# Transformer block with sparse and differential attention, gating and a feed-forward layer

A Trainium2 kernel in Tile, and a series of changes to it. Each change is traced through the code, then its result is given.

The kernel normalises `x`, transposes it into `hT` as high and low float32r parts, and forms each projection from the three matmul products listed in `PASS`. An indexer scores the keys, `topk_gen` turns the scores into `bias`, and Q, K, V and the gates go to DRAM scratch. The attention loop then runs 32 differential units followed by 64 sparse units as a software pipeline: step `i` runs every stage whose lag `l` satisfies unit index = `i - l`, sorted by its position in `u.f`. `finish_T` writes each head into a chunk of `oT`, and `branch` multiplies the four chunks by a branch weight, first for the differential heads and later for the sparse heads. The merged result goes through `w_out` and the feed-forward layer; semaphores are generated from dependencies recorded in the order in which the code writes the instructions.

## The inputs

The reference program's inputs, by name, type and shape:

~~~text
x: float32 [1, 1024, 1024]
positions: int32 [1, 1024]
norm_mix_g: float32 [1, 1024]
w_in: float32 [1, 1024, 5416]
idx_k_norm_g: float32 [1, 32]
idx_k_norm_b: float32 [1, 32]
diff_lambda_q1: float32 [1, 64]
diff_lambda_k1: float32 [1, 64]
diff_lambda_q2: float32 [1, 64]
diff_lambda_k2: float32 [1, 64]
diff_subln_g: float32 [1, 128]
gate_b: float32 [1, 2048]
w_branch_dsa: float32 [1, 512, 1024]
w_branch_diff: float32 [1, 512, 1024]
w_out: float32 [1, 1024, 1024]
norm_ffn_g: float32 [1, 1024]
w_ffn_in: float32 [1, 1024, 5632]
w_ffn_out: float32 [1, 2816, 1024]
norm_final_g: float32 [1024]
~~~

## The kernel

This version passes the check below.

~~~python
import math
from contextlib import ExitStack
import concourse.bass as bass
import concourse.tile as tile
from concourse import mybir
from concourse._compat import with_exitstack
F32 = mybir.dt.float32
F32R = mybir.dt.float32r
BF = mybir.dt.bfloat16
I32 = mybir.dt.int32
AF = mybir.ActivationFunctionType
OP = mybir.AluOpType
AX = mybir.AxisListType
PSUM = bass.MemoryType.PSUM
DRAM = bass.MemoryType.DRAM
P = 128
S = 1024
D = 1024
NT = S // P
KC = D // P
F = 2816
NF = F // P
N_TOP = 256
LAM_INIT = 0.8 - 0.6 * math.exp(-0.3 * 0)
EPS = 1e-6
SUB_EPS = 1e-5
NEG = -1e30
FILL = -3.4028235e38
GONE = -3.3e38
FREQ = [1.0, 0.1939227432012558, 0.03760603070259094, 0.007292664609849453,
        0.0014142135623842478, 0.00027424818836152554, 5.3182957344688475e-05,
        1.0313385246263351e-05]
def _pi_parts():
    v, parts = 2.0 * math.pi, []
    for _ in range(4):
        e = math.floor(math.log2(v)) - 7
        p = math.floor(v / 2.0 ** e) * 2.0 ** e
        parts.append(p)
        v -= p
    return parts
@with_exitstack
def block_kernel(ctx, tc, x, pos, g_mix, w_qk, w_v, q_scale, w_idx, w_gate, ikg, ikb, lams, sub_g, gate_b,
                 w_bdsa, w_bdiff, w_out, g_ffn, w_ffi, w_ffo, g_fin, out):
    nc = tc.nc
    V, A, G, T = nc.vector, nc.scalar, nc.gpsimd, nc.tensor
    const = ctx.enter_context(tc.tile_pool(name="const", bufs=1))
    dram = ctx.enter_context(tc.tile_pool(name="scratch", bufs=1, space=DRAM))
    ps = ctx.enter_context(tc.tile_pool(name="ps", bufs=2, space=PSUM))
    small = ctx.enter_context(tc.tile_pool(name="small", bufs=10))
    def mm_bank():
        return ps.tile([P, 512], F32, name="mm")
    def tr_bank():
        return ps.tile([P, 4, P], F32, name="tr")
    def big_bank():
        return ps.tile([P, 2, 512], F32, name="big")
    ident = const.tile([P, P], F32, name="ident")
    identb = const.tile([P, P], BF, name="identb")
    caus = const.tile([P, P], F32, name="caus")
    causb = const.tile([P, P], BF, name="causb")
    zero = const.tile([P, P], F32, name="zero")
    G.memset(zero, 0.0)
    G.memset(ident, 1.0)
    G.affine_select(ident, ident, pattern=[[-1, P]], compare_op=OP.is_equal, fill=0.0, base=0,
                    channel_multiplier=1)
    G.affine_select(caus, zero, pattern=[[-1, P]], compare_op=OP.is_ge, fill=NEG, base=0,
                    channel_multiplier=1)
    V.tensor_copy(identb, ident)
    V.tensor_copy(causb, caus)
    def column(src, n, name):
        t = const.tile([P, n], F32, name=name)
        nc.sync.dma_start(t, src)
        return t
    def row(src, n, name, pool=const):
        t = pool.tile([P, n], F32, name=name)
        nc.sync.dma_start(t, bass.AP(tensor=src.tensor, offset=src.offset, ap=[[0, P], [1, n]]))
        return t
    nhalf = const.tile([P, NT], F32, name="nhalf")
    G.memset(nhalf, -0.5)
    def rsqrt(dst, ssq, n, eps):
        k = ssq.shape[-1]
        v = small.tile([P, NT], F32, name="rs_v")
        V.tensor_scalar(v[:, :k], ssq, 1.0 / n, eps, op0=OP.mult, op1=OP.add)
        G.tensor_tensor(dst, v[:, :k], nhalf[:, :k], op=OP.pow)
    def split(hi, lo, src, lo_eng):
        A.activation(hi, src, AF.Copy)
        lo_eng.tensor_sub(lo, src, hi.bitcast(F32))
    qk_hi = [dram.tile([64, 16, S], F32, name=f"qkh{g}") for g in range(2)]
    qk_lo = [dram.tile([64, 16, S], F32, name=f"qkl{g}") for g in range(2)]
    v_dr = [dram.tile([NT, P, 512], F32, name=f"vdr{g}") for g in range(2)]
    gate_dr = [dram.tile([P, S], F32, name=f"gdr{c}") for c in range(16)]
    mb_dr = [dram.tile([P, S], F32, name=f"mbdr{c}") for c in range(KC)]
    PASS = ((0, 0), (1, 0), (0, 1))
    class Weights:
        def __init__(self, pool, raw, n, tag=""):
            self.pool, self.raw, self.n, self.tag = pool, raw, n, tag
        def get(self, src, lo_eng=G, tag="", n=None):
            w = src.shape[-1]
            raw = self.pool.tile([P, 1024], F32, name="raw", bufs=self.raw)
            nc.sync.dma_start(raw[:, :w], src)
            hi = self.pool.tile([P, 1024], F32R, name="whi" + tag, bufs=n or self.n)
            lo = self.pool.tile([P, 1024], F32R, name="wlo" + tag, bufs=n or self.n)
            split(hi[:, :w], lo[:, :w], raw[:, :w], lo_eng)
            return hi, lo
    def norm(pool, xt, grow, **kw):
        h = pool.tile([P, D], F32, **(kw or {"name": "h"}))
        sq = small.tile([P, 1], F32, name="ssq")
        A.activation(h, xt, AF.Square, accum_out=sq)
        r = small.tile([P, 1], F32, name="rstd")
        rsqrt(r, sq, D, EPS)
        V.scalar_tensor_tensor(h, xt, r, grow, op0=OP.mult, op1=OP.mult)
        return h
    def to_T(h, hi, lo):
        for q in range(2):
            pt = tr_bank()
            for j in range(4):
                k = q * 4 + j
                T.transpose(pt[:, j, :], h[:, k * P:(k + 1) * P], ident)
            split(hi[:, q * 4:q * 4 + 4, :], lo[:, q * 4:q * 4 + 4, :], pt, V)
    def halves(i):
        ext = (i + 1) * P
        return (1, ext) if ext <= 512 else (2, ext // 2)
    ph = ExitStack()
    bs = ExitStack()
    bp = bs.enter_context(tc.tile_pool(name="bias", bufs=1, side="right"))
    bias = [bp.tile([P, (i + 1) * P], BF, name=f"bias{i}") for i in range(NT)]
    for i in range(2):
        if i:
            G.memset(bias[i][:, :i * P], 0.0)
        V.tensor_copy(bias[i][:, i * P:], caus)
    hp = ph.enter_context(tc.tile_pool(name="hT", bufs=1))
    hT = [hp.tile([P, KC, S], F32R, name="hT_hi"), hp.tile([P, KC, S], F32R, name="hT_lo")]
    kst_p = ph.enter_context(tc.tile_pool(name="work", bufs=1))
    work = {i: kst_p.tile([P, (i + 1) * P], F32, name=f"score{i}") for i in range(2, NT)}
    wp1 = ph.enter_context(tc.tile_pool(name="w1", bufs=1))
    W = Weights(wp1, 2, 4)
    def rope(eng, pool, xv, tabs, half, **kw):
        x1, x2 = xv[..., 0:half], xv[..., half:2 * half]
        shp = list(x1.shape)
        a = pool.tile([shp[0], 2] + shp[1:], F32, name="rope_a", **kw)
        b = pool.tile([shp[0], 2] + shp[1:], F32, name="rope_b", **kw)
        eng.tensor_mul(a[:, 0], x1, tabs[0])
        eng.tensor_mul(a[:, 1], x2, tabs[1])
        eng.tensor_mul(b[:, 0], x2, tabs[2])
        eng.tensor_mul(b[:, 1], x1, tabs[3])
        eng.tensor_add(x1, a[:, 0], b[:, 0])
        eng.tensor_add(x2, a[:, 1], b[:, 1])
    late = ExitStack()
    ip = late.enter_context(tc.tile_pool(name="idx", bufs=2))
    kst = ip.tile([P, S], F32R, name="kst", bufs=1)
    IX = ip.tile([P, NT, 296], F32, name="ix", bufs=1)
    def idx_proj(t):
        pt = mm_bank()
        n = 0
        for k in range(KC):
            for a, b in PASS:
                T.matmul(pt[:, :296], lhsT=hT[a][:, k, t * P:(t + 1) * P],
                         rhs=wi[k // 2][b][:, (k % 2) * 296:(k % 2) * 296 + 296],
                         start=n == 0, stop=n == 23)
                n += 1
        A.activation(IX[:, t, :], pt[:, :296], AF.Copy)
    def idx_keys(rp):
        kx = IX[:, :, 256:288]
        bc = [P, NT, 32]
        mu = small.tile([P, NT], F32, name="mu")
        V.tensor_reduce(mu, kx, axis=AX.X, op=OP.add)
        V.tensor_scalar(mu, mu, 1.0 / 32, None, op0=OP.mult)
        V.tensor_sub(kx, kx, mu[:, :, None].to_broadcast(bc))
        kj = sp.tile([P, 512], F32, name="xx", bufs=4)[:, :256].rearrange("p (t d) -> p t d", t=NT)
        V.tensor_mul(kj, kx, kx)
        kvar = small.tile([P, NT], F32, name="kvar")
        V.tensor_reduce(kvar, kj, axis=AX.X, op=OP.add)
        kr = small.tile([P, NT], F32, name="krs")
        rsqrt(kr, kvar, 32, EPS)
        V.tensor_mul(kx, kx, kr[:, :, None].to_broadcast(bc))
        V.tensor_mul(kx, kx, kg[:, None, :].to_broadcast(bc))
        V.tensor_add(kx, kx, kb[:, None, :].to_broadcast(bc))
        tabs = [tb[:, :, j:j + 1, :].to_broadcast([P, NT, 9, 4]) for tb in (csI, snI) for j in range(2)]
        rope(V, rp, IX[:, :, 0:288].rearrange("p t (m d) -> p t m d", d=32), tabs, 4)
        V.tensor_scalar(IX[:, :, 288:296], IX[:, :, 288:296], 1.0 / 16, None, op0=OP.mult)
    def idx_kT(g):
        k4 = ip.tile([P, 4, 4, 32], F32, name="q4", bufs=1)
        A.activation(k4, IX[:, 4 * g:4 * g + 4, None, 256:288].to_broadcast([P, 4, 4, 32]), AF.Copy)
        tr = tr_bank()
        for j in range(4):
            T.transpose(tr[:, j, :], k4[:, j].rearrange("p a b -> p (a b)"), ident)
        ksl = kst[:, g * 512:(g + 1) * 512]
        tf = tr.rearrange("p a b -> p (a b)")
        A.activation(ksl, tf, AF.Copy)
        for q0 in (32, 96):
            V.tensor_sub(ksl[q0:q0 + 32], tf[q0:q0 + 32], ksl[q0:q0 + 32].bitcast(F32))
    ready = {"t": 1}
    def logits_gen():
        for t in range(2, NT):
            ext = (t + 1) * P
            ix = IX[:, t, :]
            qst = ip.tile([P, 8, P], F32R, name="qst")
            for g in range(2):
                q4 = ip.tile([P, 4, 4, 32], F32, name="q4", bufs=1)
                A.activation(q4, ix[:, g * P:(g + 1) * P].rearrange("p (h d) -> p h d", h=4)
                             [:, :, None, :].to_broadcast([P, 4, 4, 32]), AF.Copy)
                tr = tr_bank()
                for j in range(4):
                    T.transpose(tr[:, j, :], q4[:, j].rearrange("p a b -> p (a b)"), ident)
                A.activation(qst[:, 4 * g:4 * g + 4, :], tr, AF.Copy)
                V.tensor_sub(qst[64:128, 4 * g:4 * g + 4, :], tr[64:128],
                             qst[64:128, 4 * g:4 * g + 4, :].bitcast(F32))
            nh, w = halves(t)
            for h in range(8):
                lg = big_bank()
                for u in range(nh):
                    T.matmul(lg[:, u, :w], lhsT=qst[:, h, :], rhs=kst[:, u * w:(u + 1) * w],
                             start=True, stop=True)
                rl = ip.tile([P, S], F32, name="rl")
                rv = rl[:, :ext]
                A.activation(rv.rearrange("p (u w) -> p u w", u=nh), lg[:, :nh, :w], AF.Relu)
                wh = ix[:, 288 + h:289 + h]
                if h == 0:
                    V.tensor_scalar(work[t], rv, wh, None, op0=OP.mult)
                else:
                    V.scalar_tensor_tensor(work[t], rv, wh, work[t], op0=OP.mult, op1=OP.add)
                if h == 7:
                    G.affine_select(work[t][:, t * P:], work[t][:, t * P:], pattern=[[-1, P]],
                                    compare_op=OP.is_ge, fill=FILL, base=0, channel_multiplier=1)
                    ready["t"] = t
                yield ext * 1.3e-3 + 0.06
    def topk_gen():
        for t in range(2, NT):
            while ready["t"] < t:
                yield None
            ext = (t + 1) * P
            for _ in range(N_TOP // 8):
                m8 = small.tile([P, 8], F32, name="m8")
                V.max(m8, work[t])
                V.match_replace(work[t], m8, work[t], GONE)
                yield ext * 2.35e-3
            V.tensor_scalar(bias[t], work[t], GONE, NEG, op0=OP.not_equal, op1=OP.mult)
            yield ext * 1.2e-3
    lg_it, tk_it = logits_gen(), topk_gen()
    debt = {"us": 0.0}
    def pump(us, lg):
        debt["us"] += us
        for _ in range(lg):
            c = next(lg_it, None)
            if c is None:
                break
            debt["us"] -= c
        while debt["us"] > 0:
            c = next(tk_it, None)
            if c is None:
                debt["us"] = 0.0
                break
            debt["us"] -= c
    with tc.tile_pool(name="xin", bufs=2) as xp:
        xts = {}
        def load_x(i):
            xts[i] = xp.tile([P, D], F32, name="xt")
            nc.sync.dma_start(xts[i], x[i * P:(i + 1) * P, :])
        load_x(0)
        grow = row(g_mix, D, "grow", xp)
        load_x(1)
        hs = {0: norm(xp, xts[0], grow)}
        wi = [W.get(w_idx[j], V if j % 2 else G) for j in range(4)]
        for i in range(NT + 1):
            if i + 2 < NT:
                load_x(i + 2)
            if i + 1 < NT:
                hs[i + 1] = norm(xp, xts[i + 1], grow)
            if i < NT:
                to_T(hs.pop(i), hT[0][:, :, i * P:(i + 1) * P], hT[1][:, :, i * P:(i + 1) * P])
            if 0 <= i - 1 < NT:
                idx_proj(i - 1)
        posi = const.tile([P, NT], I32, name="posi")
        nc.sync.dma_start(posi, pos)
        gb = column(gate_b, 16, "gb")
        sg = column(sub_g, 1, "sg")
        V.tensor_scalar(sg, sg, 1.0 - LAM_INIT, None, op0=OP.mult)
        qs = column(q_scale, 1, "qs")
        kg = row(ikg, 32, "kg")
        kb = row(ikb, 32, "kb")
        lam_t = row(lams, 256, "lam_t")
    posf = const.tile([P, NT], F32, name="posf")
    V.tensor_copy(posf, posi)
    sp = late.enter_context(tc.tile_pool(name="stage", bufs=2))
    tabT = [sp.tile([P, S], F32, name=f"tab{j}", bufs=1) for j in range(2)]
    csI = const.tile([P, NT, 2, 4], F32, name="csI")
    snI = const.tile([P, NT, 2, 4], F32, name="snI")
    MAGIC = 1.5 * 2.0 ** 23
    with tc.tile_pool(name="rope", bufs=1, side="right") as rp:
        ang = rp.tile([P, NT, 8], F32, name="ang")
        kk = rp.tile([P, NT, 8], F32, name="kk")
        kh = rp.tile([P, NT, 8], F32, name="kh")
        sn = rp.tile([P, NT, 8], F32, name="sn")
        cs = rp.tile([P, NT, 8], F32, name="cs")
        for f in range(8):
            V.tensor_scalar(ang[:, :, f], posf, FREQ[f], None, op0=OP.mult)
        V.tensor_scalar(kk, ang, 1.0 / (2.0 * math.pi), None, op0=OP.mult)
        V.tensor_scalar(kk, kk, MAGIC, None, op0=OP.add)
        V.tensor_scalar(kk, kk, -MAGIC, None, op0=OP.add)
        V.tensor_scalar(kh, kk, 4096.0 * MAGIC, None, op0=OP.add)
        V.tensor_scalar(kh, kh, -4096.0 * MAGIC, None, op0=OP.add)
        V.tensor_sub(kk, kk, kh)
        for c in _pi_parts():
            V.scalar_tensor_tensor(ang, kh, -c, ang, op0=OP.mult, op1=OP.add)
            V.scalar_tensor_tensor(ang, kk, -c, ang, op0=OP.mult, op1=OP.add)
        V.tensor_scalar(ang, ang, 3.1415925, -3.1415925, op0=OP.min, op1=OP.max)
        A.activation(sn, ang, AF.Sin)
        A.activation(cs, ang, AF.Abs)
        V.tensor_scalar(cs, cs, -1.0, math.pi / 2, op0=OP.mult, op1=OP.add)
        A.activation(cs, cs, AF.Sin)
        for j in range(2):
            V.tensor_copy(csI[:, :, j, :], cs[:, :, 0:8:2])
            V.tensor_scalar(snI[:, :, j, :], sn[:, :, 0:8:2], 2.0 * j - 1.0, None, op0=OP.mult)
        for j, src in enumerate((cs, sn)):
            for g in range(2):
                wide = sp.tile([P, 512], F32, name="xx", bufs=4).rearrange("p (t a b) -> p t a b", t=4, a=8)
                V.tensor_copy(wide, src[:, 4 * g:4 * g + 4, :, None].to_broadcast([P, 4, 8, 16]))
                tr = tr_bank()
                for i in range(4):
                    T.transpose(tr[:, i, :], wide[:, i].rearrange("p a b -> p (a b)"), ident)
                A.activation(tabT[j][:, g * 512:(g + 1) * 512], tr.rearrange("p a b -> p (a b)"), AF.Copy)
        idx_keys(rp)
    nlam = const.tile([P, 1], F32, name="nlam")
    lsc = const.tile([P, 2, 64], F32, name="lsc")
    lsm = const.tile([P, 2], F32, name="lsm")
    lv = lam_t.rearrange("p (a b c) -> p a b c", a=2, b=2)
    V.tensor_mul(lsc, lv[:, :, 0, :], lv[:, :, 1, :])
    V.tensor_reduce(lsm, lsc, axis=AX.X, op=OP.add)
    A.activation(lsm, lsm, AF.Exp)
    V.tensor_sub(nlam, lsm[:, 1:2], lsm[:, 0:1])
    V.tensor_scalar(nlam, nlam, -LAM_INIT, None, op0=OP.add)
    srcs = []
    for br in range(2):
        srcs += [w_qk[br, c] for c in range(8)]
    srcs += [w_v[g, j] for g in range(4) for j in range(2)] + [w_gate[c] for c in range(16)]
    wt = {}
    def fetch(n):
        if n < len(srcs) and n not in wt:
            wt[n] = W.get(srcs[n])
    def chunk_mm(dst, w, u):
        n = 0
        for k in range(KC):
            for a, b in PASS:
                T.matmul(dst, lhsT=w[b][:, k * P:(k + 1) * P], rhs=hT[a][:, k, u * 512:(u + 1) * 512],
                         start=n == 0, stop=n == 23)
                n += 1
    def store(br, c, u, hi, lo):
        for t, dr in ((hi, qk_hi), (lo, qk_lo)):
            nc.sync.dma_start(dr[br].rearrange("d m s -> (d m) s")[c * P:(c + 1) * P, u * 512:(u + 1) * 512],
                              t.bitcast(F32))
    def st_tiles():
        return sp.tile([P, 512], F32R, name="st_hi", bufs=3), sp.tile([P, 512], F32R, name="st_lo", bufs=3)
    fetch(0)
    fetch(1)
    extra = [lambda: idx_kT(0), lambda: idx_kT(1)]
    def fill(us):
        if extra:
            extra.pop(0)()
        else:
            pump(us, 2)
    for br in range(2):
        w0 = 8 * br
        for u in range(2):
            fetch(w0 + 2 + u)
            xx = []
            for c in range(2):
                pt = mm_bank()
                chunk_mm(pt, wt[w0 + c], u)
                xx.append(sp.tile([P, 512], F32, name="xx", bufs=4))
                A.activation(xx[c], pt, AF.Copy, scale=qs[:, 0:1])
                fill(4.4)
            ct, st = (tb[:, u * 512:(u + 1) * 512] for tb in tabT)
            ra = sp.tile([P, 512], F32, name="ra", bufs=1)
            rb = sp.tile([P, 512], F32, name="rb", bufs=1)
            G.tensor_mul(ra, xx[0], ct)
            G.tensor_mul(rb, xx[1], st)
            G.tensor_sub(ra, ra, rb)
            G.tensor_mul(xx[1], xx[1], ct)
            G.tensor_mul(xx[0], xx[0], st)
            G.tensor_add(xx[1], xx[1], xx[0])
            for c, o in enumerate((ra, xx[1])):
                hi, lo = st_tiles()
                split(hi, lo, o, V)
                store(br, c, u, hi, lo)
        for c in range(2, 8):
            fetch(w0 + c + 2)
            for u in range(2):
                pt = mm_bank()
                chunk_mm(pt, wt[w0 + c], u)
                hi, lo = st_tiles()
                A.activation(hi, pt, AF.Copy, scale=qs[:, 0:1])
                V.scalar_tensor_tensor(lo, pt, qs[:, 0:1], hi.bitcast(F32), op0=OP.mult, op1=OP.subtract)
                store(br, c, u, hi, lo)
                fill(4.4)
    for g in range(4):
        w0 = 16 + 2 * g
        for s in range(4):
            if s % 2 == 0:
                fetch(w0 + 2 + s // 2)
            pt = mm_bank().rearrange("p (a b) -> p a b", a=2)
            for tt in range(2):
                t = 2 * s + tt
                n = 0
                for k in range(KC):
                    for a, b in PASS:
                        T.matmul(pt[:, tt, :], lhsT=hT[a][:, k, t * P:(t + 1) * P],
                                 rhs=wt[w0 + k // 4][b][:, (k % 4) * 256:(k % 4) * 256 + 256],
                                 start=n == 0, stop=n == 23)
                        n += 1
            xe = sp.tile([P, 512], F32, name="xx", bufs=4).rearrange("p (a b) -> p a b", a=2)
            A.activation(xe, pt, AF.Copy)
            nc.sync.dma_start(v_dr[g // 2][2 * s:2 * s + 2].rearrange("c p d -> p c d")
                              [:, :, g % 2 * 256:(g % 2 + 1) * 256], xe)
            fill(5.0)
    pump(0.0, 100)
    late.close()
    sp = ph.enter_context(tc.tile_pool(name="gst", bufs=2))
    stk = bs.enter_context(tc.tile_pool(name="stk", bufs=4, side="right"))
    def load_map(br, m):
        q = stk.tile([P, S], F32R, name="qs")
        kh_ = stk.tile([P, S], F32R, name="khs")
        kl_ = stk.tile([P, S], F32R, name="kls")
        for j in range(2):
            rows = slice(j * 64, j * 64 + 64)
            nc.sync.dma_start(q[rows].bitcast(F32), (qk_lo if j else qk_hi)[br][:, m, :])
            nc.sync.dma_start(kh_[rows].bitcast(F32), qk_hi[br][:, 8 + m, :])
            nc.sync.dma_start(kl_[rows].bitcast(F32), qk_lo[br][:, 8 + m, :])
        return q, kh_, kl_
    def load_v(br, pr):
        v = stk.tile([P, NT, P], F32, name="vt", bufs=2)
        nc.sync.dma_start(v, v_dr[br].rearrange("c p d -> p c d")[:, :, pr * P:(pr + 1) * P])
        return v
    maps, vals = {}, {}
    def load_head(br, h):
        if (br, h) in vals or h >= 4:
            return
        for m in range(2):
            maps[br, 2 * h + m] = load_map(br, 2 * h + m)
        vals[br, h] = load_v(br, h)
    load_head(0, 0)
    for c in range(16):
        fetch(24 + c + 2)
        gt = big_bank()
        for u in range(2):
            chunk_mm(gt[:, u, :], wt[24 + c], u)
        ge = sp.tile([P, S], F32, name="ge")
        A.activation(ge, gt.rearrange("p a b -> p (a b)"), AF.Sigmoid, bias=gb[:, c:c + 1])
        nc.sync.dma_start(gate_dr[c], ge)
        pump(10.2, 0)
    pump(1000.0, 0)
    ph.close()
    at = ExitStack()
    W2 = Weights(at.enter_context(tc.tile_pool(name="w2", bufs=1)), 2, 4)
    op_ = at.enter_context(tc.tile_pool(name="oT", bufs=1))
    oT = [op_.tile([P, 4, S], F32R, name="oT_hi"), op_.tile([P, 4, S], F32R, name="oT_lo")]
    at1 = ExitStack()
    ap_ = at1.enter_context(tc.tile_pool(name="att", bufs=2))
    ORDER = (7, 0, 6, 1, 5, 2, 4, 3)
    def scores(mp, t, causal):
        q, kh_, kl_ = mp
        nh, w = halves(t)
        n = max(w, 256)
        sp_ = big_bank()
        for u in range(nh):
            for j, kk_ in enumerate((kh_, kl_)):
                last = j == 1 and not (causal and u == nh - 1)
                T.matmul(sp_[:, u, :n], lhsT=q[:, t * P:(t + 1) * P], rhs=kk_[:, u * w:u * w + n],
                         start=j == 0, stop=last)
        if causal:
            T.matmul(sp_[:, nh - 1, w - P:w], lhsT=identb, rhs=causb, start=False, stop=True)
        return sp_[:, :nh, :w], nh
    def transposed(pm, t, on_act):
        at_ = ap_.tile([P, NT, P], F32, name="pT", bufs=2)
        for c0 in range(0, t + 1, 4):
            n = min(4, t + 1 - c0)
            tr = tr_bank()
            for c in range(n):
                T.transpose(tr[:, c, :], pm[:, (c0 + c) * P:(c0 + c + 1) * P], ident)
            if c0 in on_act:
                A.activation(at_[:, c0:c0 + n, :], tr[:, :n, :], AF.Copy)
            else:
                V.tensor_copy(at_[:, c0:c0 + n, :], tr[:, :n, :])
        return at_
    def pv(at_, t, v):
        o = mm_bank()
        for c in range(t + 1):
            T.matmul(o[:, :P], lhsT=at_[:, c, :], rhs=v[:, c, :], start=c == 0, stop=c == t)
        return o
    def finish_T(o_rows, chunk, scale):
        for half in range(2):
            tr = tr_bank()
            for j in range(4):
                T.transpose(tr[:, j, :], o_rows[:, half * 4 + j, :], ident)
            tf = tr.rearrange("p a b -> p (a b)")
            hi, lo = (o[:, chunk, half * 512:half * 512 + 512] for o in oT)
            if scale is None:
                split(hi, lo, tf, V)
            else:
                A.activation(hi, tf, AF.Copy, scale=scale)
                V.scalar_tensor_tensor(lo, tf, scale, hi.bitcast(F32), op0=OP.mult, op1=OP.subtract)
    def branch(wb, c):
        bt = big_bank()
        n = 0
        for k in range(4):
            for a, b in PASS:
                for u in range(2):
                    T.matmul(bt[:, u, :], lhsT=wb[k][b][:, c * P:(c + 1) * P],
                             rhs=oT[a][:, k, u * 512:(u + 1) * 512], start=n == 0, stop=n == 11)
                n += 1
        return bt.rearrange("p a b -> p (a b)")
    class Unit:
        pass
    rows_of = {}
    def rows_tile(key):
        if key not in rows_of:
            rows_of[key] = ap_.tile([P, NT, P], F32, name="oh")
        return rows_of[key]
    def diff_Q(u, m):
        sv, nh = scores(maps[0, 2 * u.h + m], u.t, True)
        mx = small.tile([P, 1], F32, name="mx")
        V.tensor_reduce(mx, sv, axis=AX.XY, op=OP.max, negate=True)
        pm = ap_.tile([P, S], F32, name=f"pm{m}", bufs=3 - m)
        sm = small.tile([P, 1], F32, name="sm")
        A.activation(pm[:, :u.ext].rearrange("p (u w) -> p u w", u=nh), sv, AF.Exp, bias=mx,
                     accum_out=sm)
        u.pm.append(pm)
        u.sm.append(sm)
    def diff_A0(u):
        u.pm, u.sm = [], []
        diff_Q(u, 0)
    def diff_A1(u):
        diff_Q(u, 1)
    def diff_X(u):
        u.rc = small.tile([P, 1], F32, name="rc")
        V.reciprocal(u.rc, u.sm[0])
        cf = small.tile([P, 1], F32, name="cf")
        V.reciprocal(cf, u.sm[1])
        V.scalar_tensor_tensor(cf, u.sm[0], nlam, cf, op0=OP.mult, op1=OP.mult)
        p0, p1 = u.pm[0][:, :u.ext], u.pm[1][:, :u.ext]
        V.scalar_tensor_tensor(p0, p1, cf, p0, op0=OP.mult, op1=OP.add)
    def diff_B(u):
        u.pT = transposed(u.pm[0], u.t, (0, 4))
    def diff_C(u):
        o = pv(u.pT, u.t, vals[0, u.h])
        ob = rows_tile((0, u.h))
        A.activation(ob[:, u.t, :], o[:, :P], AF.Copy, scale=u.rc)
        if u.last:
            jk = ap_.tile([P, NT, P], F32, name="jk", bufs=1)
            G.tensor_mul(jk, ob, ob)
            ssq = small.tile([P, NT], F32, name="ssq8")
            V.tensor_reduce(ssq, jk, axis=AX.X, op=OP.add)
            rs = small.tile([P, NT], F32, name="rs8")
            rsqrt(rs, ssq, P, SUB_EPS)
            G.tensor_mul(ob, ob, rs[:, :, None].to_broadcast([P, NT, P]))
    def diff_D(u):
        if u.last:
            finish_T(rows_of.pop((0, u.h)), u.h, sg[:, 0:1])
            if u.h == 2:
                u.wb.extend(W2.get(w_bdiff[k]) for k in range(4))
    def dsa_A(u):
        sv, nh = scores(maps[1, u.m], u.t, False)
        ms = ap_.tile([P, S], F32, name="ms", bufs=2)
        msv = ms[:, :u.ext].rearrange("p (u w) -> p u w", u=nh)
        mx = small.tile([P, 1], F32, name="mx")
        V.tensor_tensor_reduce(msv, sv, bias[u.t].rearrange("p (u w) -> p u w", u=nh), 1.0,
                               FILL, OP.add, OP.max, accum_out=mx)
        V.tensor_scalar(mx, mx, -1.0, None, op0=OP.mult)
        u.pm = ap_.tile([P, S], F32, name="pm0", bufs=3)
        u.sm = small.tile([P, 1], F32, name="sm")
        A.activation(u.pm[:, :u.ext], ms[:, :u.ext], AF.Exp, bias=mx, accum_out=u.sm)
    def dsa_B(u):
        u.rc = small.tile([P, 1], F32, name="rc")
        V.reciprocal(u.rc, u.sm)
        u.pT = transposed(u.pm, u.t, (0,))
    def dsa_C(u):
        o = pv(u.pT, u.t, vals[1, u.h])
        lo = u.m % 2 * 64
        oa = rows_tile((1, u.h))
        A.activation(oa[:, u.t, lo:lo + 64], o[:, lo:lo + 64], AF.Copy, scale=u.rc)
    def dsa_D(u):
        if u.chunk is not None:
            c = u.chunk
            bt = branch(u.wb, c)
            gt = ap_.tile([P, S], F32, name="gt")
            nc.sync.dma_start(gt, gate_dr[8 + c])
            V.tensor_mul(gt, bt, gt)
            nc.sync.dma_start(mb_dr[c], gt)
        if u.last and u.m % 2 == 1:
            finish_T(rows_of.pop((1, u.h)), u.h, None)
        if u.last and u.m == 1:
            wa.extend(W2.get(w_bdsa[k]) for k in range(4))
    units, wbd, wa = [], [], []
    for h in range(4):
        st = Unit()
        for j, t in enumerate(ORDER):
            u = Unit()
            u.br, u.h, u.t, u.ext, u.st, u.first, u.last = 0, h, t, (t + 1) * P, st, j == 0, j == NT - 1
            u.wb = wbd
            u.f = ((1, diff_X), (0, diff_A0), (2, diff_B), (0, diff_A1), (3, diff_C), (7, diff_D))
            units.append(u)
    for m in range(8):
        for j, t in enumerate(ORDER):
            u = Unit()
            u.br, u.m, u.h, u.t, u.ext, u.first, u.last = 1, m, m // 2, t, (t + 1) * P, j == 0, j == NT - 1
            u.wb = wbd
            u.chunk = j if m == 0 else None
            u.f = ((0, dsa_A), (2, dsa_B), (3, dsa_C), (7, dsa_D))
            units.append(u)
    for i in range(len(units) + 7):
        if i < len(units) and units[i].first:
            u = units[i]
            load_head(u.br, u.h)
            if u.br == 0 or u.m % 2 == 0:
                load_head(*((u.br, u.h + 1) if u.h < 3 or u.br else (1, 0)))
        todo = []
        for lag in range(8):
            if 0 <= i - lag < len(units):
                u = units[i - lag]
                todo += [(j + (u.br == 0 and 0), f, u) for j, (l, f) in enumerate(u.f) if l == lag]
        for _, f, u in sorted(todo, key=lambda z: z[0]):
            f(u)
    at1.close()
    bs.close()
    fr = ExitStack()
    acp = ctx.enter_context(tc.tile_pool(name="actAB", bufs=1, side="right"))
    actA = [acp.tile([P, KC, 512], F32R, name=f"actA{a}") for a in range(2)]
    actB = [acp.tile([P, KC, 512], F32R, name=f"actB{a}") for a in range(2)]
    wo_s = ctx.enter_context(ExitStack())
    W3 = Weights(wo_s.enter_context(tc.tile_pool(name="wo", bufs=1, side="right")), 2, 4)
    with tc.tile_pool(name="mw", bufs=2) as mw:
        wot = {}
        def fetch_o(n):
            if n < 8 and n not in wot:
                wot[n] = W3.get(w_out[n // 2, n % 2])
        def load_gate(c):
            gt = mw.tile([P, S], F32, name="gt")
            mb = mw.tile([P, S], F32, name="mb")
            nc.sync.dma_start(gt, gate_dr[c])
            nc.sync.dma_start(mb, mb_dr[c])
            return gt, mb
        gts = {0: load_gate(0)}
        for c in range(KC):
            if c + 1 < KC:
                gts[c + 1] = load_gate(c + 1)
            gt, mb = gts.pop(c)
            bt = branch(wa, c)
            V.tensor_mul(gt, bt, gt)
            V.tensor_add(gt, gt, mb)
            for half, act in enumerate((actA, actB)):
                split(act[0][:, c, :], act[1][:, c, :], gt[:, half * 512:half * 512 + 512], V)
            if c >= 4:
                fetch_o(c - 4)
    at.close()
    fx = ctx.enter_context(tc.tile_pool(name="fx", bufs=1))
    x2 = [fx.tile([P, D], F32, name=f"x2_{i}") for i in range(NT)]
    actC = [fx.tile([P, KC, 512], F32R, name=f"actC{a}") for a in range(2)]
    for i in range(NT):
        nc.sync.dma_start(x2[i], x[i * P:(i + 1) * P, :])
    wgu = {}
    def fetch_g(n):
        if n < 2 * NF and n not in wgu:
            wgu[n] = W3.get(w_ffi[n // 2 + (n % 2) * NF])
    with tc.tile_pool(name="h2in", bufs=2) as xp:
        grow = row(g_ffn, D, "grow", xp)
        hq = {}
        def h2_T(i):
            act = actC if i < 4 else actA
            sl = slice(i % 4 * P, i % 4 * P + P)
            to_T(hq.pop(i), act[0][:, :, sl], act[1][:, :, sl])
        for q in range(4):
            for i in range(NT):
                act = actA if i < 4 else actB
                pt = mm_bank()
                n = 0
                for k in range(KC):
                    for a, b in PASS:
                        T.matmul(pt[:, :256], lhsT=act[a][:, k, i % 4 * P:i % 4 * P + P],
                                 rhs=wot[2 * q + k // 4][b][:, (k % 4) * 256:(k % 4) * 256 + 256],
                                 start=n == 0, stop=n == 23)
                        n += 1
                sl = slice(q * 256, q * 256 + 256)
                V.tensor_add(x2[i][:, sl], pt[:, :256], x2[i][:, sl])
                if q == 3:
                    hq[i] = norm(xp, x2[i], grow)
                    if i:
                        h2_T(i - 1)
                    if i in (1, 3):
                        fetch_g(i // 2)
                elif i in (2, 5):
                    fetch_o(2 * q + 2 + (i == 5))
        h2_T(NT - 1)
    h2 = (actC, actA)
    with tc.tile_pool(name="wf", bufs=1) as wf, tc.tile_pool(name="fa", bufs=2) as fa:
        WF = Weights(wf, 2, 2)
        def slot(f):
            return [b.rearrange("p (s a) c -> p s (a c)", a=2)[:, f % 3, :] for b in actB]
        def ffn_out(items, i, u):
            pt = (mm_bank if u else tr_bank)()
            pt = pt if u else pt.rearrange("p a b -> p (a b)")
            n = 0
            for f, w in items:
                a_ = slot(f)
                for a, b in PASS:
                    T.matmul(pt, lhsT=a_[a][:, i * P:(i + 1) * P], rhs=w[b][:, u * 512:(u + 1) * 512],
                             start=n == 0, stop=n == 3 * len(items) - 1)
                    n += 1
            sl = slice(u * 512, u * 512 + 512)
            V.tensor_add(x2[i][:, sl], pt, x2[i][:, sl])
        done = []
        for f in range(NF):
            fetch_g(2 * f + 2)
            fetch_g(2 * f + 3)
            wg_, wu = wgu.pop(2 * f), wgu.pop(2 * f + 1)
            todo = [(i, u) for i in range(NT) for u in range(2)] if done and f < NF - 1 else []
            sa = slot(f)
            for u in range(2):
                gu = big_bank()
                for j, w in enumerate((wg_, wu)):
                    n = 0
                    for k in range(KC):
                        for a, b in PASS:
                            T.matmul(gu[:, j, :], lhsT=w[b][:, k * P:(k + 1) * P],
                                     rhs=h2[u][a][:, k, :], start=n == 0, stop=n == 23)
                            n += 1
                    if j == 0:
                        si = fa.tile([P, 512], F32, name="si")
                        A.activation(si, gu[:, 0, :], AF.Silu)
                    for _ in range(4):
                        if todo:
                            ffn_out(done, *todo.pop(0))
                sl = slice(u * 512, u * 512 + 512)
                V.tensor_mul(si, gu[:, 1, :], si)
                split(sa[0][:, sl], sa[1][:, sl], si, V)
            if f < NF - 1:
                done = []
            done.append((f, WF.get(w_ffo[f])))
        grow = wf.tile([P, D], F32, name="raw", bufs=2)
        nc.sync.dma_start(grow, bass.AP(tensor=g_fin.tensor, offset=g_fin.offset, ap=[[0, P], [1, D]]))
        for i in range(NT):
            sq = small.tile([P, 2], F32, name="ssq2")
            for u in range(2):
                sl = slice(u * 512, u * 512 + 512)
                ffn_out(done, i, u)
                si = fa.tile([P, 512], F32, name="si")
                A.activation(si, x2[i][:, sl], AF.Square, accum_out=sq[:, u:u + 1])
            V.tensor_add(sq[:, 0:1], sq[:, 0:1], sq[:, 1:2])
            r = small.tile([P, 1], F32, name="rstd")
            rsqrt(r, sq[:, 0:1], D, EPS)
            for u in range(2):
                sl = slice(u * 512, u * 512 + 512)
                V.scalar_tensor_tensor(x2[i][:, sl], x2[i][:, sl], r, grow[:, sl], op0=OP.mult, op1=OP.mult)
                nc.sync.dma_start(out[i * P:(i + 1) * P, sl], x2[i][:, sl])
def _layout(i):
    import numpy as np
    def f(n):
        return np.asarray(i[n])
    def cols(v):
        return np.ascontiguousarray(np.asarray(v).reshape(-1, P).T)
    def moving(w, n, m):
        c = w.shape[1] // n
        return np.ascontiguousarray(
            w.reshape(-1, m, P, c, n).transpose(3, 0, 2, 1, 4).reshape(c, -1, P, m * n))
    def station(w):
        c = w.shape[1] // P
        return np.ascontiguousarray(
            w.reshape(-1, P, c, P).transpose(2, 1, 0, 3).reshape(c, P, -1))
    w = f("w_in")[0]
    a = {}
    a["x"] = np.ascontiguousarray(f("x")[0])
    a["pos"] = cols(f("positions")[0])
    a["g_mix"] = np.ascontiguousarray(f("norm_mix_g")[0])
    qk = []
    for lo in (1832, 0):
        qk.append(station(np.ascontiguousarray(
            w[:, lo:lo + 1024].reshape(D, 16, 64).transpose(0, 2, 1)).reshape(D, 1024)))
    a["w_qk"] = np.stack(qk)
    a["w_v"] = moving(np.concatenate([w[:, 2856:3368], w[:, 1024:1536]], axis=1), 256, 4)
    a["q_scale"] = np.tile(np.repeat(np.float32([0.125, 1.0]), 8), 8).reshape(P, 1)
    a["w_idx"] = moving(w[:, 1536:1832], 296, 2)[0]
    a["w_gate"] = station(w[:, 3368:])
    a["ikg"] = np.ascontiguousarray(f("idx_k_norm_g")[0])
    a["ikb"] = np.ascontiguousarray(f("idx_k_norm_b")[0])
    a["lams"] = np.concatenate([f(f"diff_lambda_{n}")[0] for n in ("q1", "k1", "q2", "k2")])
    a["sub_g"] = cols(f("diff_subln_g")[0])
    a["gate_b"] = cols(f("gate_b")[0])
    a["w_bdsa"] = np.ascontiguousarray(f("w_branch_dsa")[0].reshape(4, P, D))
    a["w_bdiff"] = np.ascontiguousarray(f("w_branch_diff")[0].reshape(4, P, D))
    a["w_out"] = moving(f("w_out")[0], 256, 4)
    a["g_ffn"] = np.ascontiguousarray(f("norm_ffn_g")[0])
    a["w_ffi"] = station(f("w_ffn_in")[0])
    a["w_ffo"] = np.ascontiguousarray(f("w_ffn_out")[0].reshape(NF, P, D))
    a["g_fin"] = np.ascontiguousarray(f("norm_final_g"))
    return a
_ORDER = ["x", "pos", "g_mix", "w_qk", "w_v", "q_scale", "w_idx", "w_gate", "ikg", "ikb", "lams", "sub_g", "gate_b",
          "w_bdsa", "w_bdiff", "w_out", "g_ffn", "w_ffi", "w_ffo", "g_fin"]
def kernel(**inputs):
    import concourse.bacc as _bacc
    from concourse.bass_utils import run_bass_kernel_spmd as _run
    nc = _bacc.Bacc("TRN2", target_bir_lowering=False, num_devices=1)
    lay = _layout(inputs)
    arrays, args = {}, []
    for name in _ORDER:
        v = lay[name]
        arrays[f"in_{name}_dram"] = v
        args.append(nc.dram_tensor(f"in_{name}_dram", v.shape, mybir.dt.from_np(v.dtype),
                                   kind="ExternalInput").ap())
    args.append(nc.dram_tensor("out_0_dram", (S, D), F32, kind="ExternalOutput").ap())
    with tile.TileContext(nc) as tc:
        block_kernel(tc, *args)
    r = _run(nc, [arrays], core_ids=[0])
    return r.results[0]["out_0_dram"].reshape(1, S, D)
~~~

## The check

Each version is built for the chip and then run in the instruction-level simulator with its race detector on. The run must end, and the outputs must be finite and agree with the reference within bounds. A version can fail by a data race (a PSUM bank conflict among them), a semaphore race, a deadlock, NaN or inf, wrong values, a read of memory that it has not written, or a refusal by the build. The simulator fills memory that was never written with NaN and refuses most reads of bytes that still belong to an earlier tile. Tile gives a tile its slot at its first write; tiles of one tag take their slots in the order in which the code first writes them, while other ready work may be reordered; a deadlock over slots is found when the kernel is built.

## Change 1, to the kernel above

~~~diff
--- before.py
+++ after.py
@@ -656,12 +656,14 @@
     for i in range(NT):
         nc.sync.dma_start(x2[i], x[i * P:(i + 1) * P, :])
     wgu = {}
+    VF = (3,)
     def fetch_g(n):
         if n < 2 * NF and n not in wgu:
-            wgu[n] = W3.get(w_ffi[n // 2 + (n % 2) * NF])
+            wgu[n] = W3.get(w_ffi[n // 2 + (n % 2) * NF], V if n in VF else G)
     with tc.tile_pool(name="h2in", bufs=2) as xp:
         grow = row(g_ffn, D, "grow", xp)
         hq = {}
+        LH, NH = 2, 3
         def h2_T(i):
             act = actC if i < 4 else actA
             sl = slice(i % 4 * P, i % 4 * P + P)
@@ -680,9 +682,9 @@
                 sl = slice(q * 256, q * 256 + 256)
                 V.tensor_add(x2[i][:, sl], pt[:, :256], x2[i][:, sl])
                 if q == 3:
-                    hq[i] = norm(xp, x2[i], grow)
-                    if i:
-                        h2_T(i - 1)
+                    hq[i] = norm(xp, x2[i], grow, name="h", bufs=NH)
+                    if i >= LH:
+                        h2_T(i - LH)
                     if i in (1, 3):
                         fetch_g(i // 2)
                 elif i in (2, 5):
~~~

The change computes the low part of `wgu[3]` on `V`, gives `h` three buffers, and calls `h2_T` two iterations behind `norm` instead of one. Two things are to be checked: whether every `hq` entry from 0 to `NT - 1` is transposed into `actC` or `actA` before the feed-forward matmuls, and whether each `h` slot stays held until its transposes have read it.

The sweep with `q == 3` runs `i` from 0 to 7. `if i >= LH:` with `LH` = 2 issues `h2_T(i - LH)` for entries 0 to 5. After the loop stands one call, `h2_T(NT - 1)`, which is entry 7. Entry 6 is stored in `hq` and never popped. Its target is `actA`, columns 256 to 383, since 6 % 4 = 2. Those columns keep what the merge loop's `split` put there: the gated mix of tokens 256 to 383.

For the slots, `norm` of `i` precedes `h2_T(i - 2)`, so three `h` tiles are live, and `NH` is 3. Tile `i` takes the slot of tile `i - 3`, whose transposes were issued one iteration earlier and hold it until they have read. That place holds. `V` computes the same difference for `wgu[3]` as `G` would.

With `h2 = (actC, actA)`, the matmuls of `u` = 1 read all 512 columns of `actA`. The bytes are written, so nothing refuses the read, but output rows 768 to 895 get a feed-forward term from other tokens' mix data.

Verdict: it gives wrong values.

Result: the version gave wrong values.

~~~text
output 0 (1, 1024, 1024): relative error 4.698e-01 (under 2e-2 is asked for); farthest at (0, 869, 663): 8.860342979431152 for -8.135371208190918
~~~

## Change 2, to the kernel above

~~~diff
--- before.py
+++ after.py
@@ -189,21 +189,26 @@
         for q0 in (32, 96):
             V.tensor_sub(ksl[q0:q0 + 32], tf[q0:q0 + 32], ksl[q0:q0 + 32].bitcast(F32))
     ready = {"t": 1}
+    def idx_q(t, g, qst):
+        q4 = ip.tile([P, 4, 4, 32], F32, name="q4", bufs=1)
+        A.activation(q4, IX[:, t, g * P:(g + 1) * P].rearrange("p (h d) -> p h d", h=4)
+                     [:, :, None, :].to_broadcast([P, 4, 4, 32]), AF.Copy)
+        tr = tr_bank()
+        for j in range(4):
+            T.transpose(tr[:, j, :], q4[:, j].rearrange("p a b -> p (a b)"), ident)
+        A.activation(qst[:, 4 * g:4 * g + 4, :], tr, AF.Copy)
+        V.tensor_sub(qst[64:128, 4 * g:4 * g + 4, :], tr[64:128],
+                     qst[64:128, 4 * g:4 * g + 4, :].bitcast(F32))
     def logits_gen():
+        nq = None
         for t in range(2, NT):
             ext = (t + 1) * P
             ix = IX[:, t, :]
-            qst = ip.tile([P, 8, P], F32R, name="qst")
-            for g in range(2):
-                q4 = ip.tile([P, 4, 4, 32], F32, name="q4", bufs=1)
-                A.activation(q4, ix[:, g * P:(g + 1) * P].rearrange("p (h d) -> p h d", h=4)
-                             [:, :, None, :].to_broadcast([P, 4, 4, 32]), AF.Copy)
-                tr = tr_bank()
-                for j in range(4):
-                    T.transpose(tr[:, j, :], q4[:, j].rearrange("p a b -> p (a b)"), ident)
-                A.activation(qst[:, 4 * g:4 * g + 4, :], tr, AF.Copy)
-                V.tensor_sub(qst[64:128, 4 * g:4 * g + 4, :], tr[64:128],
-                             qst[64:128, 4 * g:4 * g + 4, :].bitcast(F32))
+            if nq is None:
+                nq = ip.tile([P, 8, P], F32R, name="qst")
+                idx_q(t, 0, nq)
+                idx_q(t, 1, nq)
+            qst = nq
             nh, w = halves(t)
             for h in range(8):
                 lg = big_bank()
@@ -218,6 +223,10 @@
                     V.tensor_scalar(work[t], rv, wh, None, op0=OP.mult)
                 else:
                     V.scalar_tensor_tensor(work[t], rv, wh, work[t], op0=OP.mult, op1=OP.add)
+                if h in (3, 5) and t + 1 < NT:
+                    if h == 3:
+                        nq = ip.tile([P, 8, P], F32R, name="qst")
+                    idx_q(t + 1, (h - 3) // 2, nq)
                 if h == 7:
                     G.affine_select(work[t][:, t * P:], work[t][:, t * P:], pattern=[[-1, P]],
                                     compare_op=OP.is_ge, fill=FILL, base=0, channel_multiplier=1)
@@ -454,6 +463,8 @@
     oT = [op_.tile([P, 4, S], F32R, name="oT_hi"), op_.tile([P, 4, S], F32R, name="oT_lo")]
     at1 = ExitStack()
     ap_ = at1.enter_context(tc.tile_pool(name="att", bufs=2))
+    SP, WL = 4, 4
+    LB, LC, LD, NP = 2, 3, 7, 3
     ORDER = (7, 0, 6, 1, 5, 2, 4, 3)
     def scores(mp, t, causal):
         q, kh_, kl_ = mp
@@ -480,10 +491,10 @@
             else:
                 V.tensor_copy(at_[:, c0:c0 + n, :], tr[:, :n, :])
         return at_
-    def pv(at_, t, v):
+    def pv(at_, t, v, sl_=slice(0, P)):
         o = mm_bank()
         for c in range(t + 1):
-            T.matmul(o[:, :P], lhsT=at_[:, c, :], rhs=v[:, c, :], start=c == 0, stop=c == t)
+            T.matmul(o[:, sl_], lhsT=at_[:, c, :], rhs=v[:, c, sl_], start=c == 0, stop=c == t)
         return o
     def finish_T(o_rows, chunk, scale):
         for half in range(2):
@@ -518,7 +529,7 @@
         sv, nh = scores(maps[0, 2 * u.h + m], u.t, True)
         mx = small.tile([P, 1], F32, name="mx")
         V.tensor_reduce(mx, sv, axis=AX.XY, op=OP.max, negate=True)
-        pm = ap_.tile([P, S], F32, name=f"pm{m}", bufs=3 - m)
+        pm = ap_.tile([P, S], F32, name=f"pm{m}", bufs=2 if m else NP)
         sm = small.tile([P, 1], F32, name="sm")
         A.activation(pm[:, :u.ext].rearrange("p (u w) -> p u w", u=nh), sv, AF.Exp, bias=mx,
                      accum_out=sm)
@@ -544,7 +555,7 @@
         ob = rows_tile((0, u.h))
         A.activation(ob[:, u.t, :], o[:, :P], AF.Copy, scale=u.rc)
         if u.last:
-            jk = ap_.tile([P, NT, P], F32, name="jk", bufs=1)
+            jk = ap_.tile([P, S], F32, name="gt").rearrange("p (a b) -> p a b", a=NT)
             G.tensor_mul(jk, ob, ob)
             ssq = small.tile([P, NT], F32, name="ssq8")
             V.tensor_reduce(ssq, jk, axis=AX.X, op=OP.add)
@@ -564,7 +575,7 @@
         V.tensor_tensor_reduce(msv, sv, bias[u.t].rearrange("p (u w) -> p u w", u=nh), 1.0,
                                FILL, OP.add, OP.max, accum_out=mx)
         V.tensor_scalar(mx, mx, -1.0, None, op0=OP.mult)
-        u.pm = ap_.tile([P, S], F32, name="pm0", bufs=3)
+        u.pm = ap_.tile([P, S], F32, name="pm0", bufs=NP)
         u.sm = small.tile([P, 1], F32, name="sm")
         A.activation(u.pm[:, :u.ext], ms[:, :u.ext], AF.Exp, bias=mx, accum_out=u.sm)
     def dsa_B(u):
@@ -572,7 +583,7 @@
         V.reciprocal(u.rc, u.sm)
         u.pT = transposed(u.pm, u.t, (0,))
     def dsa_C(u):
-        o = pv(u.pT, u.t, vals[1, u.h])
+        o = pv(u.pT, u.t, vals[1, u.h], slice(u.m % 2 * 64, u.m % 2 * 64 + 64))
         lo = u.m % 2 * 64
         oa = rows_tile((1, u.h))
         A.activation(oa[:, u.t, lo:lo + 64], o[:, lo:lo + 64], AF.Copy, scale=u.rc)
@@ -586,7 +597,7 @@
             nc.sync.dma_start(mb_dr[c], gt)
         if u.last and u.m % 2 == 1:
             finish_T(rows_of.pop((1, u.h)), u.h, None)
-        if u.last and u.m == 1:
+        if u.last and u.m == WL:
             wa.extend(W2.get(w_bdsa[k]) for k in range(4))
     units, wbd, wa = [], [], []
     for h in range(4):
@@ -602,17 +613,18 @@
             u = Unit()
             u.br, u.m, u.h, u.t, u.ext, u.first, u.last = 1, m, m // 2, t, (t + 1) * P, j == 0, j == NT - 1
             u.wb = wbd
-            u.chunk = j if m == 0 else None
-            u.f = ((0, dsa_A), (2, dsa_B), (3, dsa_C), (7, dsa_D))
+            n = 8 * m + j
+            u.chunk = n // SP if n % SP == 0 and n // SP < KC else None
+            u.f = ((0, dsa_A), (LB, dsa_B), (LC, dsa_C), (LD, dsa_D))
             units.append(u)
-    for i in range(len(units) + 7):
+    for i in range(len(units) + 9):
         if i < len(units) and units[i].first:
             u = units[i]
             load_head(u.br, u.h)
             if u.br == 0 or u.m % 2 == 0:
                 load_head(*((u.br, u.h + 1) if u.h < 3 or u.br else (1, 0)))
         todo = []
-        for lag in range(8):
+        for lag in range(10):
             if 0 <= i - lag < len(units):
                 u = units[i - lag]
                 todo += [(j + (u.br == 0 and 0), f, u) for j, (l, f) in enumerate(u.f) if l == lag]
~~~

The change prefetches `qst` through `idx_q`, narrows `pv` for `dsa_C`, moves `jk` to `gt`, spreads `branch` chunks over more units and fetches `wa` later. Two things are to be checked: whether `oT` holds all four differential heads at every `branch(u.wb, c)` call, and whether `qst` holds tile `t`'s queries through all eight heads while `nq` is refilled.

`SP` = 4 puts `u.chunk` 0 to 7 on sparse units n = 0, 4, ..., 28. Unit n has index 32 + n and `LD` = 7, so its `dsa_D` runs at step 39 + n. The last differential unit, index 31, writes chunk 3 of `oT` at step 38, so `branch(u.wb, 0)` at step 39 finds all four heads. Unit n = 15 has `u.m` = 1 and is `last`: at step 54, `finish_T(rows_of.pop((1, u.h)), u.h, None)` overwrites chunk 0 of both `oT` tiles with sparse head 0. Chunks 4 to 7 call `branch` at steps 55, 59, 63 and 67, and their k = 0 matmuls multiply `w_bdiff[0]` by that sparse head. The recorded dependencies place these reads after the overwrite.

Tag `qst` has two slots. At `h == 3` of tile `t`, `nq` becomes a new tile, filled at h = 3 and h = 5, while `qst` still names tile `t`'s. The next iteration takes it by `qst = nq`. That place holds.

`mb_dr[4]` to `mb_dr[7]` therefore hold wrong differential sums for every token, and `w_out` spreads them over the output.

Verdict: it gives wrong values.

Result: the version gave wrong values.

~~~text
output 0 (1, 1024, 1024): relative error 4.684e-01 (under 2e-2 is asked for); farthest at (0, 847, 53): 0.7514081001281738 for 8.633334159851074
~~~

## Change 3, to the kernel above

~~~diff
--- before.py
+++ after.py
@@ -71,7 +71,7 @@
         nc.sync.dma_start(t, src)
         return t
     def row(src, n, name, pool=const):
-        t = pool.tile([P, n], F32, name=name)
+        t = pool.tile([P, n], F32, name=name, bufs=1)
         nc.sync.dma_start(t, bass.AP(tensor=src.tensor, offset=src.offset, ap=[[0, P], [1, n]]))
         return t
     nhalf = const.tile([P, NT], F32, name="nhalf")
@@ -189,21 +189,26 @@
         for q0 in (32, 96):
             V.tensor_sub(ksl[q0:q0 + 32], tf[q0:q0 + 32], ksl[q0:q0 + 32].bitcast(F32))
     ready = {"t": 1}
+    def idx_q(t, g, qst):
+        q4 = ip.tile([P, 4, 4, 32], F32, name="q4", bufs=1)
+        A.activation(q4, IX[:, t, g * P:(g + 1) * P].rearrange("p (h d) -> p h d", h=4)
+                     [:, :, None, :].to_broadcast([P, 4, 4, 32]), AF.Copy)
+        tr = tr_bank()
+        for j in range(4):
+            T.transpose(tr[:, j, :], q4[:, j].rearrange("p a b -> p (a b)"), ident)
+        A.activation(qst[:, 4 * g:4 * g + 4, :], tr, AF.Copy)
+        V.tensor_sub(qst[64:128, 4 * g:4 * g + 4, :], tr[64:128],
+                     qst[64:128, 4 * g:4 * g + 4, :].bitcast(F32))
     def logits_gen():
+        nq = None
         for t in range(2, NT):
             ext = (t + 1) * P
             ix = IX[:, t, :]
-            qst = ip.tile([P, 8, P], F32R, name="qst")
-            for g in range(2):
-                q4 = ip.tile([P, 4, 4, 32], F32, name="q4", bufs=1)
-                A.activation(q4, ix[:, g * P:(g + 1) * P].rearrange("p (h d) -> p h d", h=4)
-                             [:, :, None, :].to_broadcast([P, 4, 4, 32]), AF.Copy)
-                tr = tr_bank()
-                for j in range(4):
-                    T.transpose(tr[:, j, :], q4[:, j].rearrange("p a b -> p (a b)"), ident)
-                A.activation(qst[:, 4 * g:4 * g + 4, :], tr, AF.Copy)
-                V.tensor_sub(qst[64:128, 4 * g:4 * g + 4, :], tr[64:128],
-                             qst[64:128, 4 * g:4 * g + 4, :].bitcast(F32))
+            if nq is None:
+                nq = ip.tile([P, 8, P], F32R, name="qst")
+                idx_q(t, 0, nq)
+                idx_q(t, 1, nq)
+            qst = nq
             nh, w = halves(t)
             for h in range(8):
                 lg = big_bank()
~~~

The change gives every `row` tile one buffer, moves the query transposes into `idx_q`, and has `logits_gen` take `qst` from the variable `nq`. Two things are to be checked: whether one buffer for `grow` suffices for all its readers in each pool, and whether `qst` holds the queries of tile `t` in every iteration of `logits_gen`.

`row` creates `grow` once in pool `xin` and once in pool `h2in`. Each is written by one DMA and read by the eight `norm` calls inside its `with` block. `kg`, `kb` and `lam_t` have names of their own in `const`, which already has `bufs=1`. No second tile of any of these tags is ever written, so one buffer suffices.

`logits_gen` sets `nq = None` before the loop. At t = 2 the test `if nq is None:` is true, and both `idx_q` calls fill the tile from `IX[:, 2]`. No later line assigns `nq`. For t = 3 to 7 the test is false, and `qst = nq` names the tile with the queries of tokens 256 to 383.

The matmuls with `lhsT=qst[:, h, :]` then score those queries against `kst`, while `wh` comes from tile `t`. The tile is written and held, so no read is refused. `work[3]` to `work[7]` carry another tile's logits, `topk_gen` marks the wrong 256 keys in `bias[t]`, and sparse attention for tokens 384 to 1023 attends to the wrong keys.

Verdict: it gives wrong values.

Result: the version gave wrong values.

~~~text
output 0 (1, 1024, 1024): relative error 5.308e-01 (under 2e-2 is asked for); farthest at (0, 857, 231): -4.901538848876953 for 5.62737512588501
~~~

## Change 4, to the kernel above

~~~diff
--- before.py
+++ after.py
@@ -603,7 +603,7 @@
             u.br, u.m, u.h, u.t, u.ext, u.first, u.last = 1, m, m // 2, t, (t + 1) * P, j == 0, j == NT - 1
             u.wb = wbd
             u.chunk = j if m == 0 else None
-            u.f = ((0, dsa_A), (2, dsa_B), (3, dsa_C), (7, dsa_D))
+            u.f = ((0, dsa_A), (2, dsa_B), (3, dsa_C), (4, dsa_D))
             units.append(u)
     for i in range(len(units) + 7):
         if i < len(units) and units[i].first:
~~~

The change runs `dsa_D` four steps after `dsa_A` instead of seven, leaving the other stages' lags as they were. Two things are to be checked: whether every `dsa_C` write to an `oh` tile is issued before `finish_T` pops and reads that tile, and whether all four differential chunks of `oT` are written before the first `branch(u.wb, c)` reads them.

An `oh` tile for sparse head `h` is filled by the 16 units of m = 2h and 2h + 1. `dsa_C` has lag 3, and the `last` unit of the odd `m` calls `finish_T` at lag 4, one step after its own `dsa_C`. All 16 writes are issued before the pop. The next unit's `dsa_C` uses another key and the other `oh` slot. That place holds.

Differential units have indices 0 to 31, and `diff_D` keeps lag 7. Heads 0, 1 and 2 reach `oT` at steps 14, 22 and 30; head 3, whose last unit is index 31, reaches chunk 3 at step 38. The first sparse unit has index 32 and `chunk` 0, so with lag 4 its `branch(u.wb, c)` runs at step 36.

That `branch` reads k = 0, 1 and 2, which are written, then `oT[0][:, 3, ...]`, which no instruction has written. The `oT` pool was opened after `ph.close()`, so those bytes still belong to a tile of the closed phase, and the read is refused there.

Verdict: it reads memory that it has not written, or goes out of bounds.

Result: the version read memory that it had not written, or went out of bounds.

~~~text
RuntimeError: Attempt to read data for sbuf tensor oT_hi_4693 (id: 613) accessed memory that's potentially conflicting with
  - hT_lo_129 (line 131, id: 21)
~~~

## Change 5, to the kernel above

~~~diff
--- before.py
+++ after.py
@@ -544,7 +544,7 @@
         ob = rows_tile((0, u.h))
         A.activation(ob[:, u.t, :], o[:, :P], AF.Copy, scale=u.rc)
         if u.last:
-            jk = ap_.tile([P, NT, P], F32, name="jk", bufs=1)
+            jk = ap_.tile([P, S], F32, name="gt").rearrange("p (a b) -> p a b", a=NT)
             G.tensor_mul(jk, ob, ob)
             ssq = small.tile([P, NT], F32, name="ssq8")
             V.tensor_reduce(ssq, jk, axis=AX.X, op=OP.add)
~~~

The change allocates the squares scratch `jk` in `diff_C` under tag `gt` of pool `ap_`, viewed as `NT` blocks, replacing its own one-buffer tag. Two things are to be checked: whether the two `gt` slots serve `jk` and the gate tiles of `dsa_D` without a circular wait, and whether the rearranged view matches `ob` element for element.

Pool `ap_` has `bufs=2`, so tag `gt` has two slots. `diff_C` of the `last` unit of each head runs at steps 10, 18, 26 and 34, giving four `jk` tiles; the eight gate tiles of `dsa_D` come at steps 39 to 46. Each `jk` is written by `G.tensor_mul(jk, ob, ob)` and read only by the `V.tensor_reduce` into `ssq`, which needs no further `gt` tile. The third `jk` waits for the first one's reduce, and gate tiles 0 and 1 wait for the reduces of heads 2 and 3. Gate tile 2 waits until tile 0 has been multiplied and stored to `mb_dr[0]`. Every wait points to an earlier tile whose readers depend on nothing later in the tag, so no circle closes.

The tile is `[P, S]` with S = 1024. `rearrange("p (a b) -> p a b", a=NT)` with `NT` = 8 gives b = 128, the shape `[P, NT, P]` of `ob`. The reduce over `AX.X` sums 128 squares per row tile into `ssq`, which is `[P, NT]`. The view matches `ob` element for element, so the normalisation gets the same sums.

Verdict: it passes the check.

Result: the version passed the check.
